# A change to a kernel

A Trainium2 kernel in raw Bass. Each change is traced through the code before it is run; then its result is given, and at the end why.

## The inputs

From the reference program:

~~~python
D_MODEL = 1024
BATCH = 1
SEQ = 2048
DEPTH = 1
CHUNK = 64
MIX_WIDTH = D_MODEL
ATTN_WIDTH = MIX_WIDTH // 2
HEAD_DIM = 64
N_Q_HEADS = ATTN_WIDTH // HEAD_DIM
N_KV_HEADS = 2
GQA_GROUP = N_Q_HEADS // N_KV_HEADS
WINDOW = 128
WINDOW_CHUNKS = WINDOW // CHUNK
ROPE_DIM = HEAD_DIM // 4
ROPE_THETA = 500000.0
HGRN_WIDTH = MIX_WIDTH - ATTN_WIDTH
HGRN_EXPAND = 128
HGRN_HEADS = HGRN_WIDTH // HGRN_EXPAND
HGRN_DK = HGRN_EXPAND
HGRN_DV = HGRN_WIDTH // HGRN_HEADS
D_FF = -(-8 * D_MODEL // (3 * 256)) * 256
RMS_EPS = 1e-6
NEG_INF = -1e30
Q_A = N_Q_HEADS * HEAD_DIM
KV_A = N_KV_HEADS * HEAD_DIM
IN_WIDTH = Q_A + 2 * KV_A + 4 * HGRN_WIDTH
SPLIT_POINTS = (Q_A, Q_A + KV_A, Q_A + 2 * KV_A, Q_A + 2 * KV_A + HGRN_WIDTH, Q_A + 2 * KV_A + 2 * HGRN_WIDTH, Q_A + 2 * KV_A + 3 * HGRN_WIDTH)
kernel_name = 'hymba_swa_sink_hgrn2_block'
_drawn_inputs = setup_inputs
def setup_inputs(seed: int = 0) -> dict:
    key = jax.random.key(seed)
    ks = jax.random.split(key, 12)
    def nrm(k, shape, scale):
        return jax.random.normal(k, shape, jnp.float32) * scale
    return {
        'x': nrm(ks[0], (BATCH, SEQ, D_MODEL), 1.0),
        'w_in': nrm(ks[1], (DEPTH, D_MODEL, IN_WIDTH), D_MODEL ** -0.5),
        'w_out': nrm(ks[2], (DEPTH, MIX_WIDTH, D_MODEL), MIX_WIDTH ** -0.5),
        'norm1_w': 1.0 + nrm(ks[3], (DEPTH, D_MODEL), 0.02),
        'norm2_w': 1.0 + nrm(ks[4], (DEPTH, D_MODEL), 0.02),
        'q_norm_w': 1.0 + nrm(ks[5], (DEPTH, HEAD_DIM), 0.02),
        'k_norm_w': 1.0 + nrm(ks[6], (DEPTH, HEAD_DIM), 0.02),
        'attn_sinks': nrm(ks[7], (DEPTH, N_Q_HEADS), 0.5),
        'hgrn_lb_logits': nrm(ks[8], (DEPTH + 1, HGRN_WIDTH), 0.5),
        'hgrn_gnorm_w': 1.0 + nrm(ks[9], (DEPTH, HGRN_DV), 0.02),
        'w_gate_up': nrm(ks[10], (DEPTH, D_MODEL, 2 * D_FF), D_MODEL ** -0.5),
        'w_down': nrm(ks[11], (DEPTH, D_FF, D_MODEL), D_FF ** -0.5),
    }
def setup_inputs(seed=0):
    import zlib
    import numpy as np
    out = dict(_drawn_inputs(seed))
    spreads = {}
    factors = {'norm1_w': 4.594,
     'norm2_w': 12.67,
     'q_norm_w': 8.0,
     'k_norm_w': 8.0,
     'attn_sinks': 8.0,
     'hgrn_gnorm_w': 5.866}
    for name, (base, spread) in spreads.items():
        noise = np.random.default_rng([zlib.crc32(name.encode()), seed]).standard_normal(out[name].shape)
        drawn = base * np.exp(spread * noise) if base else spread * noise
        out[name] = __import__('jax').numpy.asarray(drawn.astype(out[name].dtype))
    for name, factor in factors.items():
        out[name] = (out[name] * factor).astype(out[name].dtype)
    return out
~~~

## The kernel

This version passes the check below. Parts that the changes do not touch are left out, as marked.

~~~python
from contextlib import ExitStack
import numpy as np
import concourse.bass as bass
from concourse import mybir
F32 = mybir.dt.float32
F32R = mybir.dt.float32r
BF16 = mybir.dt.bfloat16
U32 = mybir.dt.uint32
ALU = mybir.AluOpType
ACT = mybir.ActivationFunctionType
AX = mybir.AxisListType
P = 128
SEQ, D = 2048, 1024
KT = D // P
CHUNK = 64
HD = 64
N_Q, N_KV = 8, 2
SLOTS = N_Q + N_KV
ROPE = HD // 4
HG = 4
D_FF = 2816
FT = D_FF // P
EPS = 1e-6
NEG = -1e30
TB = 512
NB = SEQ // TB
TT = TB // P
NC = TB // CHUNK
# ... lines 29 to 34 stand in the diff
NW = len(CHUNKS) + D // WC
FIRST_HEAD = {"F0": 0, "F1": 1, "F23": 2, "Q01": 0, "Q23": 2}
HALF_CHUNKS = [n for n, c in enumerate(CHUNKS) if c[2] < WC]
WHOLE_CHUNKS = [n for n in range(NW) if n not in HALF_CHUNKS]
def chunk_name(n):
    return CHUNKS[n][0] if n < len(CHUNKS) else f"WO{n - len(CHUNKS)}"
def chunk_groups(n):
    name = chunk_name(n)
    return CHUNKS[n][2] // P if name in FIRST_HEAD else TT
GROUPS_TO = [sum(chunk_groups(m) for m in range(n)) for n in range(NW + 1)]
N_GROUPS = GROUPS_TO[NW]
CHUNK_AT = {chunk_name(n): n for n in range(NW)}
def block_steps():
    at = {}
    def after(name, group, *steps):
        at.setdefault((name, group), []).extend(steps)
# ... lines 51 to 87 left out
    for n in range(NW):
        for g in range(chunk_groups(n)):
# ... lines 90 to 94 left out
            steps += at.pop((chunk_name(n), g), [])
            if g == 0 and chunk_groups(n) > 1:
                steps.append(("split", n + 1))
    assert not at, at
    return steps
STEPS = block_steps()
TR_KINDS = ("qT", "pt", "kt", "ds", "yt", "xT")
TR_USES = [s for s in STEPS if s[0] in TR_KINDS]
assert len(TR_USES) % 2 == 0
class Signal:
    def __init__(self, nc, ctx, name, per_pass, ahead=0):
        self.sem = ctx.enter_context(nc.semaphore(name))
        self.per_pass, self.ahead = per_pass, ahead
# ... lines 108 to 115 stand in the diff
        if at is None:
# ... lines 117 to 122 stand in the diff
            before_last()
        pe.matmul(out, stationary[0](k), moving[0](k), start=(k == 0), stop=False)
# ... lines 125 to 138 stand in the diff
    n1w = put("a_n1w", [P, KT], F32)
    gnw = put("a_gnw", [P, 1], F32)
    lb_in = put("a_lb_in", [P, 2, HG], F32)
# ... lines 142 to 144 left out
    neg_half = put("a_neg_half", [P, SLOTS], F32)
# ... lines 146 to 149 left out
    w_stage = [put(f"a_w_stage{s}", [P, KT, WC], F32) for s in range(2)]
    w_hi = [put(f"a_w_hi{s}", [P, KT, WC], F32R) for s in range(2)]
    w_lo = [put(f"a_w_lo{s}", [P, KT, WC], F32R) for s in range(2)]
# ... lines 153 to 156 left out
    arena = mem.at
# ... lines 158 to 162 left out
    x_res = [put(f"a_x_res{s}", [P, TT, WC], F32) for s in range(2)]
# ... lines 164 to 183 left out
    prob_at = mem.at
# ... lines 185 to 191 left out
    junk = put("a_junk", [P, D], BF16, at=prob_at)
    o_sq = put("a_o_sq", [P, TT, P], BF16)
    ss = put("a_ss", [P, TT], F32)
# ... lines 195 to 198 left out
    o_rs = put("a_o_rs", [P, TT], F32)
    top = put("a_top", [P, 2, 4], F32)
    neg_top = put("a_neg_top", [P, 2, 4], F32)
# ... lines 202 to 207 stand in the diff
    tr = [bank(f"a_tr{s}") for s in range(2)]
    sc = [bank(f"a_sc{s}") for s in range(2)]
    pvb = bank("a_pv")
    hb = bank("a_hb")
    consts_in = sem("consts_in")
# ... lines 213 to 220 left out
    ss_ready = signal("ss_ready", 1, 1)
    ms_ready = signal("ms_ready", 1, 1)
    x_rs_ready = signal("x_rs_ready", 1, 1)
    xn_ready = signal("xn_ready", 1, 1)
    h_hi_ready = signal("h_hi_ready", KT, KT)
# ... lines 226 to 259 left out
    o_rs_ready = signal("o_rs_ready", HG)
    hb_read = signal("hb_read", HG, 1)
    y_nat_ready = signal("y_nat_ready", HG)
# ... lines 263 to 268 stand in the diff
               "kt": (k_nat_ready, lambda s: s[1] + 1), "ds": (state_ready, lambda s: s[1] + 1),
               "yt": (yH_ready, lambda s: s[1] + 1), "xT": (hT_ready, lambda s: s[1] + 1)}
    pj_read = []
    counts = {}
    for n in range(NW):
        kind = chunk_name(n)[:2] if chunk_name(n)[:2] in ("KV", "QA", "WO") else chunk_name(n)[0]
        for g in range(chunk_groups(n)):
            counts[kind] = counts.get(kind, 0) + 1
            s = {"F": f_ready, "Q": q_ready, "G": g_ready, "KV": kv_ready, "QA": qa_ready, "I": i_ready,
                 "WO": res_done}[kind]
            pj_read.append((s, counts[kind]))
    blk = ctx.enter_context(nc.Block())
    @blk.sync
    def _(sp):
        def load(n):
            m = n % NW
            if m in HALF_CHUNKS:
                sp.dma_start(w_stage[n % 2][:, :, 0:P], dram["w_half"][HALF_CHUNKS.index(m)]).then_inc(w_loaded[n % 2], 16)
            else:
                sp.dma_start(w_stage[n % 2][:, :, :], dram["w_whole"][WHOLE_CHUNKS.index(m)]).then_inc(w_loaded[n % 2], 16)
        load(0)
        for name, tile in (("ident", ident), ("causal", causal), ("qk_weight", qk_weight), ("sink", sink),
                           ("n1w", n1w), ("gnw", gnw), ("lb", lb_in), ("not_start", None)):
            if tile is not None:
                sp.dma_start(tile[:], dram[name]).then_inc(consts_in, 16)
        with sp.Fori(0, NB) as b:
            for n in range(1, NW + 1):
                sp.wait_ge(w_lo_ready.sem, w_lo_ready.upto(b, max(n - 2, 0)))
                load(n)
    @blk.gpsimd
    def _(pool):
        def wait(sem, value):
            pool.wait_ge(sem, value)
            pool.sem_inc(pool_waited, 1)
        def load_block(b):
            pool.dma_start(x_in[:], dram["x_pad"][bass.ds(b, 1)].rearrange("o (t p) d -> p (o t) d", p=P)).then_inc(x_loaded, 16)
            pool.dma_start(rope[:], dram["rope"][bass.ds(b, 1)].rearrange("o p t c -> p (o t) c")).then_inc(rope_loaded, 16)
        load_block(0)
        pool.memset(neg_half[:], -0.5)
        pool.memset(ones_row[:], 1.0)
        pool.memset(penalty[:, 0:CHUNK], 0.0)
        pool.memset(penalty[:, CHUNK:P], NEG)
        pool.memset(kT[:], 0.0)
# ... lines 312 to 317 stand in the diff
        def power(out, in_, width, ready, done, value, shape=None):
            pool.drain()
            pool.wait_ge(ready.sem, value)
            pool.tensor_tensor(out, in_, neg_half[:, 0:width], ALU.pow).then_inc(done.sem, 1)
        pool.drain()
        power(x_rs[:], ss[:], TT, ms_ready, x_rs_ready, ms_ready.upto(-1, 1))
        x_cols = dram["x_pad"].rearrange("b (t p) (c n) -> b p t c n", p=P, n=WC)
        mid_cols = x_mid.rearrange("(b t p) (c n) -> b p t c n", b=NB, p=P, n=WC)
        with pool.Fori(0, NB) as b:
# ... lines 327 to 333 stand in the diff
                if kind == "vmix":
                    wait(kv_ready.sem, kv_ready.upto(b, TT))
                    pool.drain()
                    pool.tensor_copy(v_even[CHUNK:P, 0, :], v_even[CHUNK:P, TT, :])
                    pool.drain()
                    pool.tensor_copy(v_even[0:CHUNK, 0:TT, :], v_nat[0:CHUNK, :, :])
                    pool.drain()
# ... lines 341 to 344 left out
                elif kind == "sc" and step[1] == 1:
                    wait(sc_full.sem, sc_full.upto(b, 2))
                    pool.drain()
                    pool.memset(penalty[:, CHUNK:P], 0.0)
                elif kind == "xload":
                    wait(kT_full.sem, kT_full.upto(b, 1))
# ... lines 351 to 358 left out
                elif kind == "proj" and chunk_name(step[1]).startswith("WO") and step[2] == TT - 1:
                    c = step[1] - len(CHUNKS)
                    store_res(c)
                    wait(xr_stored[c % 2], b * 32 + 16 * (c // 2 + 1))
# ... lines 363 to 365 left out
    def _(act):
        def split(b, n):
# ... lines 368 to 372 left out
            cols = P if n % NW in HALF_CHUNKS else WC
            act.activation(w_hi[s][:, :, 0:cols], w_stage[s][:, :, 0:cols], ACT.Copy).then_inc(w_hi_ready.sem, 1)
        def square_x(b):
            act.wait_ge(x_loaded, b * 16 + 32)
            for t in range(TT):
                last = act.activation(junk[:], x_in[:, t, :], ACT.Square, accum_out=ss[:, t:t + 1])
                if t < TT - 1:
                    act.drain()
            last.then_inc(ss_ready.sem, 1)
        def evacuate_x(b, k, use):
            act.wait_ge(tr_full.sem, tr_full.upto(b, use + 1))
            act.activation(hT_hi[:, k, :], tr[use % 2][:], ACT.Copy, scale=n1w[:, k:k + 1]).then_inc(h_hi_ready.sem, 1)
        act.wait_ge(consts_in, 7 * 16)
# ... lines 386 to 391 left out
        with act.Fori(0, NB) as b:
# ... lines 393 to 398 left out
            for step in STEPS:
# ... lines 400 to 402 left out
                if kind == "split":
                    split(b, step[1])
                elif kind == "proj":
# ... lines 406 to 411 stand in the diff
                        act.activation(f_gate[FIRST_HEAD[name] + g][:], ps[:], ACT.Sigmoid).then_inc(f_ready.sem, 1)
                    elif name in FIRST_HEAD:
                        act.activation(q_h[FIRST_HEAD[name] + g][:], ps[:], ACT.Silu).then_inc(q_ready.sem, 1)
                    elif name[0] == "G":
                        c0 = WC * (name == "G23")
                        act.activation(g_nat[:, g, c0:c0 + WC], ps[:, 0:WC], ACT.Silu).then_inc(g_ready.sem, 1)
                    elif name == "KV":
                        act.activation(qk[:, g, N_Q:SLOTS, :], ps[:, 0:P].rearrange("p (s d) -> p s d", d=HD), ACT.Copy)
                        act.activation(v_nat[:, g, :], ps[:, P:2 * P], ACT.Copy).then_inc(kv_ready.sem, 1)
                    elif name[:2] == "QA":
                        half = int(name[2])
                        act.activation(qk[:, g, half:N_Q:2, :], ps[:, 0:WC].rearrange("p (s d) -> p s d", d=HD), ACT.Copy).then_inc(qa_ready.sem, 1)
                    else:
                        c0 = WC * (name == "I23")
                        act.activation(i_nat[:, g, c0:c0 + WC], ps[:, 0:WC], ACT.Copy).then_inc(i_ready.sem, 1)
# ... lines 427 to 432 left out
                elif kind == "hb":
# ... lines 434 to 439 left out
                    act.drain()
                    act.activation(t_a[:], t_a[:], ACT.Exp, scale=-1.0)
                    act.activation(t_b[:], t_b[:], ACT.Exp).then_inc(e_ready.sem, 1)
                elif kind == "qT":
                    j = step[1]
                    act.wait_ge(tr_full.sem, tr_full.upto(b, use + 1))
                    act.activation(qT[:, :, j, :], tr[use % 2][:].rearrange("p (c q) -> p c q", q=CHUNK), ACT.Copy).then_inc(qT_ready.sem, 1)
                elif kind == "kT":
# ... lines 448 to 450 left out
                    act.drain()
                    act.activation(kT[:], ps, ACT.Copy)
                    act.activation(kT_even[:, :, 0:CHUNK], ps[:, :, 0:CHUNK], ACT.Copy)
                    act.activation(kT_even[:, 1:TT, CHUNK:P], ps[:, 0:TT - 1, CHUNK:P], ACT.Copy).then_inc(kT_ready.sem, 1)
# ... lines 455 to 463 left out
                elif kind == "pt":
                    u = step[1]
                    act.wait_ge(tr_full.sem, tr_full.upto(b, use + 1))
                    act.activation(probT[u % 2][:].rearrange("p i c -> p (i c)"), tr[use % 2][:], ACT.Copy).then_inc(probT_ready.sem, 1)
                elif kind == "pv":
                    t = step[1]
                    act.wait_ge(pv_full.sem, pv_full.upto(b, t + 1))
                    act.activation(yA_hi[:, :, t * P:(t + 1) * P].rearrange("p j (c q) -> p j c q", c=2),
                                   pvb[:].rearrange("p (c j q) -> p j c q", c=2, j=4), ACT.Copy).then_inc(yA_hi_ready.sem, 1)
                elif kind == "kt":
                    h = step[1]
                    act.wait_ge(tr_full.sem, tr_full.upto(b, use + 1))
                    act.activation(k_nat[:].rearrange("p t c -> p (t c)"), tr[use % 2][:], ACT.Copy).then_inc(k_nat_ready.sem, 1)
# ... lines 477 to 482 left out
                elif kind == "yt":
                    h = step[1]
                    act.wait_ge(tr_full.sem, tr_full.upto(b, use + 1))
                    act.activation(yH_hi[h][:], tr[use % 2][:], ACT.Copy, scale=gnw[:, 0:1]).then_inc(yH_hi_ready.sem, 1)
# ... lines 487 to 493 left out
    def _(pe):
        def transpose_x(b, k, use, after=None):
            if k == 0:
                pe.wait_ge(xn_ready.sem, xn_ready.upto(b, 1))
            for t in range(TT):
                last = pe.transpose(tr[use % 2][:, t * P:(t + 1) * P], x_in[:, t, k * P:(k + 1) * P], ident[:])
            last.then_inc(tr_full.sem, 1)
        def bank_read(b, use):
            if use >= 2:
                read, index = tr_read[TR_USES[use - 2][0]]
# ... lines 504 to 511 left out
        with pe.Fori(0, NB) as b:
            use = 0
            pe.wait_ge(hT_ready.sem, hT_ready.upto(b, 0))
            for step in STEPS:
                kind = step[0]
                if kind == "proj":
                    n, g = step[1:]
                    name, at, s = chunk_name(n), GROUPS_TO[n] + g, n % 2
                    if g == 0:
                        pe.wait_ge(w_lo_ready.sem, w_lo_ready.upto(b, n))
                    read, index = pj_read[at - 2]
                    pe.wait_ge(read.sem, read.upto(b, index) if at >= 2 else res_done.upto(b, 0))
                    if name in FIRST_HEAD:
                        cols = slice(g * P, (g + 1) * P)
# ... lines 526 to 554 left out
                elif kind == "sc":
# ... lines 556 to 559 left out
                    for kv in range(N_KV):
# ... lines 561 to 563 left out
                        for cc in range(2):
                            keys = kT if cc else kT_even
                            for jj in range(2):
                                i = 2 * cc + jj
                                first = t == 0 and cc == 0
# ... lines 569 to 615 left out
                elif kind == "o":
# ... lines 617 to 619 left out
                    for t in range(TT):
                        cols = slice(t * P, (t + 1) * P)
                        pe.matmul(hb[:, cols], att_m[:, t, :], i_nat[:, t, h * P:(h + 1) * P], start=True, stop=True)
                        for cc in range(2):
                            at = t * P + cc * CHUNK
# ... lines 625 to 640 left out
    def _(dve):
        def split(b, n):
            s = n % 2
            cols = P if n % NW in HALF_CHUNKS else WC
# ... lines 645 to 680 left out
        with dve.Fori(0, NB) as b:
            use = 0
            for step in STEPS:
# ... lines 684 to 740 left out
                elif kind == "hc":
# ... lines 742 to 745 left out
                    dve.drain()
                    dve.tensor_tensor(f_gate[h][:], f_gate[h][:], t_a[:], ALU.mult)
                    dve.tensor_tensor(q_h[h][:], q_h[h][:], t_b[:], ALU.mult).then_inc(gates_ready.sem, 1)
                elif kind == "sm1":
# ... lines 750 to 752 left out
                    dve.drain()
                    dve.scalar_tensor_tensor(out=top[:, s, :], in0=top[:, s, :], scalar=HD ** -0.5, in1=sink[:, kv, :], op0=ALU.mult, op1=ALU.max)
                    dve.drain()
                    dve.tensor_scalar(neg_top[:, s, :], top[:, s, :], -1.0, None, ALU.mult)
                    dve.tensor_tensor(sink_less[:, s, :], sink[:, kv, :], top[:, s, :], ALU.subtract).then_inc(sink_less_ready.sem, 1)
                elif kind == "sm2":
# ... lines 759 to 761 left out
                    dve.drain()
                    dve.reciprocal(denom[:, s, :], denom[:, s, :])
                    dve.drain()
                    dve.tensor_tensor(prob[s][:], prob[s][:], denom[:, s, :, None].broadcast_to([P, 4, P]), ALU.mult).then_inc(prob_ready.sem, 1)
# ... lines 766 to 772 left out
                elif kind == "att":
                    h = step[1]
                    dve.wait_ge(att_full.sem, att_full.upto(b, h + 1))
                    dve.sem_inc(dve_waited, 1)
                    dve.copy_predicated(att_m[:], causal[:].broadcast_to([P, TT, P]), hb[:].rearrange("p (t c) -> p t c", c=P)).then_inc(att_ready.sem, 1)
                elif kind == "ds" and step[2] == 1:
# ... lines 779 to 781 left out
                    for c in range(NC):
                        dve.drain()
# ... lines 784 to 787 left out
                elif kind == "on1":
                    h = step[1]
                    dve.wait_ge(o_sq_ready.sem, o_sq_ready.upto(b, h + 1))
                    dve.tensor_scalar(o_ss[:], o_ss[:], 1.0 / P, EPS, ALU.mult, ALU.add).then_inc(o_ms_ready.sem, 1)
                elif kind == "on2":
                    h = step[1]
                    dve.wait_ge(o_rs_ready.sem, o_rs_ready.upto(b, h + 1))
                    dve.tensor_tensor(y_nat[:], hb[:].rearrange("p (t c) -> p t c", c=P), o_rs[:, :, None].broadcast_to([P, TT, P]), ALU.mult).then_inc(hb_read.sem, 1)
                elif kind == "on3":
                    h = step[1]
                    dve.drain()
                    dve.wait_ge(g_ready.sem, g_ready.upto(b, TT if h < 2 else 2 * TT))
                    dve.tensor_tensor(y_nat[:], y_nat[:], g_nat[:, :, h * P:(h + 1) * P], ALU.mult).then_inc(y_nat_ready.sem, 1)
# ... lines 801 to 806 left out
                elif kind == "n1b":
                    scale_x(b)
                elif kind == "xT":
# ... lines 810 to 824 stand in the diff
    gu_stage = [put(f"b_gu_stage{s}", [P, KT, 2 * P], F32) for s in range(2)]
    gu_hi = [put(f"b_gu_hi{s}", [P, KT, 2 * P], F32R) for s in range(2)]
    gu_lo = [put(f"b_gu_lo{s}", [P, KT, 2 * P], F32R) for s in range(2)]
    dn_stage = [put(f"b_dn_stage{s}", [P, D], F32) for s in range(2)]
    dn_hi = [put(f"b_dn_hi{s}", [P, D], F32R) for s in range(2)]
    dn_lo = [put(f"b_dn_lo{s}", [P, D], F32R) for s in range(2)]
# ... lines 831 to 854 stand in the diff
    h_ready = signal("b_h_ready", HT)
    gu_full = signal("gu_full", 4 * FT, 5)
# ... lines 857 to 904 stand in the diff
                act.activation(gu_hi[s][:], gu_stage[s][:], ACT.Copy).then_inc(gu_hi_ready.sem, 1)
            def split_dn(j, s):
# ... lines 907 to 959 stand in the diff
                    pe.matmul(wide[t % 2][:, cols], a_hi[s][:, rows], dn_hi[s][:, cols], start=True, stop=False)
# ... lines 961 to 991 stand in the diff
                dve.wait_ge(gu_hi_ready.sem, half * FT + (j + 1))
                low(gu_lo[s][:], gu_stage[s][:], gu_hi[s][:], gu_lo_ready)
# ... lines 994 to 1045 stand in the diff
    angle = np.arange(SEQ, dtype=np.float32)[:, None] * inv[None, :].astype(np.float32)
    c, s = np.cos(angle).astype(np.float32), np.sin(angle).astype(np.float32)
    table = np.concatenate([c, c, -s, s], axis=1).reshape(NB, TT, P, 4 * half).transpose(0, 2, 1, 3)
    return np.ascontiguousarray(np.concatenate([table, table[:1]]))
def laid_out(x, w_in, w_out, norm1_w, norm2_w, q_norm_w, k_norm_w, attn_sinks, hgrn_lb_logits, hgrn_gnorm_w,
# ... lines 1051 to 1054 left out
    heads = w_out[:N_Q * HD].reshape(2, 4, HD, D)
    rows = np.concatenate([heads.transpose(1, 0, 2, 3).reshape(N_Q * HD, D), w_out[N_Q * HD:]])
    whole = [by_k(w_in[:, c:c + n]) for _, c, n in CHUNKS if n == WC] + [by_k(rows[:, c:c + WC]) for c in range(0, D, WC)]
# ... lines 1058 to 1079 left out
def kernel(**inputs):
# ... lines 1081 to 1084 left out
    dram = {k: nc.dram_tensor(k, a.shape, mybir.dt.from_np(a.dtype), kind="ExternalInput").ap() for k, a in arrays.items()}
# ... lines 1086 to 1089 left out
~~~

## The check

Each version is built for the chip and then run in the instruction-level simulator with its race detector on. The run must end, and the outputs must be finite and agree with the reference within bounds. A version can fail by a data race, a semaphore race, a deadlock, NaN or inf, wrong values, a read of memory that it has not written, or a refusal by the build. The simulator fills memory that was never written with NaN and refuses most reads of bytes that still belong to an earlier tile.

## Change 1, to the kernel above

~~~diff
--- before.py
+++ after.py
@@ -29,6 +29,7 @@
 WC = 256
 TH = 1024
 HT = TH // P
+XN = 3
 CHUNKS = [("KV", 512, 256), ("QA0", 0, 256), ("QA1", 256, 256), ("F0", 1280, 128), ("F1", 1408, 128),
           ("Q01", 768, 256), ("I01", 1792, 256), ("G01", 2304, 256), ("F23", 1536, 256), ("Q23", 1024, 256),
           ("I23", 2048, 256), ("G23", 2560, 256)]
@@ -108,8 +109,8 @@
     def upto(self, n_pass, k):
         return n_pass * self.per_pass + (k + self.ahead)
 class Places:
-    def __init__(self, nc):
-        self.nc, self.at = nc, (nc.sbuf_base + 63) // 64 * 64
+    def __init__(self, nc, at=0):
+        self.nc, self.at = nc, at or (nc.sbuf_base + 63) // 64 * 64
     def put(self, name, shape, dt, at=None):
         size = int(np.prod(shape[1:])) * (2 if dt == BF16 else 4)
         offset = self.at if at is None else at
@@ -117,6 +118,12 @@
             self.at += (size + 31) // 32 * 32
             assert self.at <= self.nc.sbuf_usable_end, (name, self.at)
         return self.nc.alloc_sbuf_tensor_at(name, list(shape), dt, offset=offset)
+class Kept:
+    def __init__(self, nc):
+        mem = Places(nc)
+        self.ident = mem.put("ident", [P, P], F32)
+        self.mid_ms = mem.put("mid_ms", [P, NB * TT], F32)
+        self.end = mem.at
 def three_passes(pe, out, stationary, moving, before_last=None):
     for k in range(KT):
         if k == KT - 1 and before_last is not None:
@@ -125,14 +132,14 @@
         pe.matmul(out, stationary[0](k), moving[1](k), start=False, stop=False)
         last = pe.matmul(out, stationary[1](k), moving[0](k), start=False, stop=(k == KT - 1))
     return last
-def build_phase_a(nc, ctx, dram, x_mid):
+def build_phase_a(nc, ctx, dram, x_mid, kept):
     def sem(name):
         return ctx.enter_context(nc.semaphore(name))
     def signal(name, per_pass, ahead=0):
         return Signal(nc, ctx, name, per_pass, ahead)
-    mem = Places(nc)
+    ident, mid_ms = kept.ident, kept.mid_ms
+    mem = Places(nc, kept.end)
     put = mem.put
-    ident = put("a_ident", [P, P], F32)
     causal = put("a_causal", [P, 1, P], U32)
     qk_weight = put("a_qk_weight", [P, 2, HD], F32)
     sink = put("a_sink", [P, N_KV, 4], F32)
@@ -202,6 +209,9 @@
     sink_less = put("a_sink_less", [P, 2, 4], F32)
     sink_e = put("a_sink_e", [P, 2, 4], F32)
     denom = put("a_denom", [P, 2, 4], F32)
+    mid_ss = put("a_mid_ss", [P, TT, 4], F32)
+    mid_sum = put("a_mid_sum", [P, TT], F32)
+    mid_old = put("a_mid_old", [P, (NB - 1) * TT], F32)
     def bank(name):
         return ctx.enter_context(nc.psum_tensor(name, [P, 512], F32))
     pj = [bank(f"a_pj{s}") for s in range(2)]
@@ -263,6 +273,8 @@
     yH_hi_ready = signal("yH_hi_ready", HG)
     yH_ready = signal("yH_ready", HG)
     res_done = signal("res_done", 4 * TT, 1)
+    mid_squared = signal("mid_squared", 4 * TT)
+    mid_ready = signal("mid_ready", 1, 1)
     pool_waited, dve_waited = sem("pool_waited"), sem("dve_waited")
     pool_set, dve_set, act_set = sem("pool_set"), sem("dve_set"), sem("act_set")
     tr_read = {"qT": (qT_ready, lambda s: s[1] + 1), "pt": (probT_ready, lambda s: s[1] + 1),
@@ -312,6 +324,7 @@
         pool.memset(v_even[:], 0.0)
         pool.memset(carry[:], 0.0)
         pool.memset(att_m[:], 0.0)
+        pool.memset(mid_ms[:], 0.0)
         pool.memset(not_start[:], 1.0)
         pool.drain()
         pool.memset(not_start[:].rearrange("p (c s) -> p c s", s=CHUNK)[:, :, 0:1], 0.0).then_inc(pool_set, 1)
@@ -327,7 +340,7 @@
             def load_res(c, b=b):
                 pool.dma_start(x_res[c % 2][:], x_cols[bass.ds(b, 1), :, :, c, :].rearrange("o p t n -> p (o t) n")).then_inc(xr_loaded[c % 2], 16)
             def store_res(c, b=b):
-                wait(res_done.sem, res_done.upto(b, TT * (c + 1)))
+                wait(mid_squared.sem, mid_squared.upto(b, TT * (c + 1)))
                 pool.dma_start(mid_cols[bass.ds(b, 1), :, :, c, :].rearrange("o p t n -> p (o t) n"), x_res[c % 2][:]).then_inc(xr_stored[c % 2], 16)
             for step in STEPS:
                 kind = step[0]
@@ -406,6 +419,12 @@
                     n, g = step[1:]
                     name, ps = chunk_name(n), pj[(GROUPS_TO[n] + g) % 2]
                     if name.startswith("WO"):
+                        c = n - len(CHUNKS)
+                        if g == 0:
+                            act.drain()
+                        act.wait_ge(res_done.sem, res_done.upto(b, TT * c + g + 1))
+                        act.activation(junk[:, g * WC:(g + 1) * WC], x_res[c % 2][:, g, :], ACT.Square,
+                                       accum_out=mid_ss[:, g, c:c + 1]).then_inc(mid_squared.sem, 1)
                         continue
                     act.wait_ge(pj_full.sem, pj_full.upto(b, GROUPS_TO[n] + g + 1))
                     if name[0] == "F":
@@ -810,15 +829,22 @@
                     evacuate_x(b, step[1], use)
                 if kind in TR_KINDS:
                     use += 1
-def build_phase_b(nc, ctx, dram, x_mid, out):
+            dve.tensor_copy(mid_old[:], mid_ms[:, TT:])
+            dve.wait_ge(mid_squared.sem, mid_squared.upto(b, 4 * TT))
+            dve.tensor_reduce(mid_sum[:], mid_ss[:], AX.X, ALU.add)
+            dve.drain()
+            dve.tensor_copy(mid_ms[:, 0:(NB - 1) * TT], mid_old[:])
+            dve.tensor_scalar(mid_ms[:, (NB - 1) * TT:], mid_sum[:], 1.0 / D, EPS, ALU.mult, ALU.add).then_inc(mid_ready.sem, 1)
+def build_phase_b(nc, ctx, dram, x_mid, out, kept):
     def sem(name):
         return ctx.enter_context(nc.semaphore(name))
     def signal(name, per_pass, ahead=0):
         return Signal(nc, ctx, name, per_pass, ahead)
-    put = Places(nc).put
-    ident = put("b_ident", [P, P], F32)
+    ident, mid_ms = kept.ident, kept.mid_ms
+    put = Places(nc, kept.end).put
     n2w = put("b_n2w", [P, D], F32)
-    neg_half = put("b_neg_half", [P, 4], F32)
+    neg_half = put("b_neg_half", [P, HT], F32)
+    rs = put("b_rs", [P, NB * TT], F32)
     h_hi = put("b_h_hi", [P, KT, TH], F32R)
     h_lo = put("b_h_lo", [P, KT, TH], F32R)
     acc = put("b_acc", [P, HT, D], F32)
@@ -831,24 +857,23 @@
     a_hi = [put(f"b_a_hi{s}", [P, TH], F32R) for s in range(2)]
     a_lo = [put(f"b_a_lo{s}", [P, TH], F32R) for s in range(2)]
     silu = [put(f"b_silu{s}", [P, 512], F32) for s in range(2)]
-    a_full = [put(f"b_a_full{s}", [P, 512], F32) for s in range(2)]
-    xn = [put(f"b_xn{s}", [P, D], F32) for s in range(2)]
-    ss = put("b_ss", [P, HT], F32)
-    rs = put("b_rs", [P, HT], F32)
-    gu = [ctx.enter_context(nc.psum_tensor(f"b_gu{s}", [P, 512], F32)) for s in range(4)]
+    a_full = silu
+    xn = [put(f"b_xn{s}", [P, D], F32) for s in range(XN)]
+    gate_up = [ctx.enter_context(nc.psum_tensor(f"b_gate_up{s}", [P, D], F32)) for s in range(2)]
+    gu = [gate_up[g // 2][:, (g % 2) * 512:(g % 2 + 1) * 512] for g in range(4)]
     wide = [ctx.enter_context(nc.psum_tensor(f"b_wide{s}", [P, D], F32)) for s in range(2)]
-    consts_in, consts_set, pool_waited = sem("b_consts_in"), sem("b_consts_set"), sem("b_pool_waited")
+    n2w_in, consts_set, pool_waited = sem("b_n2w_in"), sem("b_consts_set"), sem("b_pool_waited")
+    rs_ready = sem("b_rs_ready")
     gu_loaded = [sem(f"gu_loaded{s}") for s in range(2)]
     dn_loaded = [sem(f"dn_loaded{s}") for s in range(2)]
+    first_xn_loaded = [sem(f"first_xn_loaded{s}") for s in range(XN)]
+    xn_loaded = [sem(f"xn_loaded{s}") for s in range(XN)]
     acc_loaded = [sem(f"acc_loaded{s}") for s in range(2)]
-    stored = sem("stored")
+    stored = [sem(f"stored{s}") for s in range(2)]
     gu_hi_ready = signal("gu_hi_ready", FT)
     gu_lo_ready = signal("gu_lo_ready", FT, 2)
     dn_hi_ready = signal("dn_hi_ready", FT)
     dn_lo_ready = signal("dn_lo_ready", FT, 2)
-    ss_ready = signal("b_ss_ready", 2)
-    ms_ready = signal("b_ms_ready", 2)
-    rs_ready = signal("b_rs_ready", 2)
     xn_ready = signal("b_xn_ready", HT)
     xT_full = signal("b_xT_full", HT)
     h_hi_ready = signal("b_h_hi_ready", HT)
@@ -857,48 +882,72 @@
     silu_ready = signal("silu_ready", 2 * FT, 2)
     a_full_ready = signal("a_full_ready", 2 * FT, 2)
     a_hi_ready = signal("a_hi_ready", 2 * FT)
-    a_ready = signal("a_ready", 2 * FT)
+    a_ready = signal("a_ready", 2 * FT, 2)
     dn_full = signal("dn_full", HT * FT, 17)
     acc_done = signal("acc_done", HT * FT, 2)
-    def tiles(eng, whole):
-        whole(0, 0, down=False)
+    def middle_tiles(eng, whole):
         with eng.Fori(0, (FT - 2) // 2) as i:
             whole(2 * i + 1, 1)
             whole(2 * i + 2, 0)
-        whole(FT - 1, 1)
+    def xT_bank(t):
+        return gate_up[t % 2 if t < 4 else 1][:]
+    mid = x_mid.rearrange("(h t p) d -> h p t d", h=2, p=P)
+    out_v = out.rearrange("(h t p) d -> h p t d", h=2, p=P)
+    def xn_slot(half, t):
+        return (half * HT + t) % XN
+    def load_xn(eng, half, t):
+        s = xn_slot(half, t)
+        eng.dma_start(xn[s][:], mid[half, :, t, :]).then_inc((first_xn_loaded if half * HT + t < XN else xn_loaded)[s], 16)
     blk = ctx.enter_context(nc.Block())
     @blk.sync
     def _(sp):
-        sp.dma_start(ident[:], dram["ident"]).then_inc(consts_in, 16)
-        sp.dma_start(n2w[:], dram["n2w"]).then_inc(consts_in, 16)
-        with sp.Fori(0, 2) as half:
+        load_xn(sp, 0, 0)
+        sp.dma_start(n2w[:], dram["n2w"]).then_inc(n2w_in, 16)
+        for t in range(1, XN):
+            load_xn(sp, 0, t)
+        for half in range(2):
             with sp.Fori(0, FT // 2) as i:
                 for s in range(2):
                     sp.wait_ge(gu_lo_ready.sem, half * FT + (2 * i + (s + 1)))
                     sp.dma_start(gu_stage[s][:], dram["w_gu"][bass.ds(2 * i + s, 1)].rearrange("o p k n -> p (o k) n")).then_inc(gu_loaded[s], 16)
                     sp.wait_ge(dn_lo_ready.sem, half * FT + (2 * i + (s + 1)))
                     sp.dma_start(dn_stage[s][:], dram["w_dn"][bass.ds(2 * i + s, 1)].rearrange("o p n -> p (o n)")).then_inc(dn_loaded[s], 16)
-    mid = x_mid.rearrange("(h q t p) d -> h q p t d", h=2, q=2, p=P)
-    out_v = out.rearrange("(h q t p) d -> h q p t d", h=2, q=2, p=P)
     @blk.gpsimd
     def _(pool):
         pool.memset(neg_half[:], -0.5).then_inc(consts_set, 1)
         pool.wait_ge(consts_set, 1)
-        with pool.Fori(0, 2) as half:
-            for q in range(2):
-                pool.dma_start(acc[:, 4 * q:4 * q + 4, :], mid[bass.ds(half, 1), q].rearrange("o p t d -> p (o t) d")).then_inc(acc_loaded[q], 16)
-            for q in range(2):
-                pool.drain()
-                pool.wait_ge(ms_ready.sem, ms_ready.upto(half, q + 1))
-                pool.tensor_tensor(rs[:, 4 * q:4 * q + 4], ss[:, 4 * q:4 * q + 4], neg_half[:], ALU.pow).then_inc(rs_ready.sem, 1)
-            for q in range(2):
-                pool.wait_ge(acc_done.sem, acc_done.upto(half, HT * (FT - 1) + 4 * q + 4))
-                pool.sem_inc(pool_waited, 1)
-                pool.dma_start(out_v[bass.ds(half, 1), q].rearrange("o p t d -> p (o t) d"), acc[:, 4 * q:4 * q + 4, :]).then_inc(stored, 16)
-            pool.wait_ge(stored, half * 32 + 32)
+        for first, last in ((0, 2), (2, HT), (HT, 2 * HT)):
+            pool.tensor_tensor(rs[:, first:last], mid_ms[:, first:last], neg_half[:, 0:last - first], ALU.pow).then_inc(rs_ready, 1)
+        def load_more_xn(half, t):
+            pool.wait_ge(xT_full.sem, xT_full.upto(half, t + 1))
+            load_xn(pool, half, t + XN)
+        def load_acc(half, q):
+            if half:
+                pool.wait_ge(stored[q], 64 * half)
+            pool.dma_start(acc[:, 4 * q:4 * q + 4, :], mid[half, :, 4 * q:4 * q + 4, :]).then_inc(acc_loaded[q], 16)
+        def store(half, t):
+            pool.wait_ge(acc_done.sem, acc_done.upto(half, HT * (FT - 1) + t + 1))
+            pool.dma_start(out_v[half, :, t, :], acc[:, t, :]).then_inc(stored[t // 4], 16)
+        for half in range(2):
+            for t in range(XN):
+                if half:
+                    pool.wait_ge(xT_full.sem, xT_full.upto(half, t + 1 - XN))
+                    load_xn(pool, half, t)
+            for t in range(HT):
+                if t + XN < HT:
+                    load_more_xn(half, t)
+                if half:
+                    store(half - 1, t)
+                if t == HT // 2:
+                    load_acc(half, 0)
+            load_acc(half, 1)
+        for t in range(HT):
+            store(1, t)
+        for q in range(2):
+            pool.wait_ge(stored[q], 128)
     @blk.scalar
     def _(act):
-        with act.Fori(0, 2) as half:
+        for half in range(2):
             def split_gu(j, s):
                 act.wait_ge(gu_loaded[s], half * (8 * FT) + (j - s) * 8 + 16)
                 act.wait_ge(gu_full.sem, half * (4 * FT) + (j * 4 + 1))
@@ -907,53 +956,59 @@
                 act.wait_ge(dn_loaded[s], half * (8 * FT) + (j - s) * 8 + 16)
                 act.wait_ge(dn_full.sem, half * (HT * FT) + (j * HT + 1))
                 act.activation(dn_hi[s][:], dn_stage[s][:], ACT.Copy).then_inc(dn_hi_ready.sem, 1)
-            for t in range(HT):
-                if t % 4 == 0:
-                    act.wait_ge(acc_loaded[t // 4], half * 16 + 16)
-                if t % 4 == 0 and t:
-                    pass
-                last = act.activation(silu[0][:].bitcast(BF16), acc[:, t, :], ACT.Square, accum_out=ss[:, t:t + 1])
-                if t % 4 == 3:
-                    last.then_inc(ss_ready.sem, 1)
-                act.drain()
-            split_gu(0, 0)
-            for t in range(HT):
+            def h_high(t):
                 act.wait_ge(xT_full.sem, xT_full.upto(half, t + 1))
-                act.activation(h_hi[:, :, t * P:(t + 1) * P], wide[t % 2][:].rearrange("p (k c) -> p k c", c=P), ACT.Copy).then_inc(h_hi_ready.sem, 1)
-            def whole(j, s, down=True):
-                static_last = isinstance(j, int) and j == FT - 1
-                if not static_last:
+                act.activation(h_hi[:, :, t * P:(t + 1) * P], xT_bank(t).rearrange("p (k c) -> p k c", c=P), ACT.Copy).then_inc(h_hi_ready.sem, 1)
+            def gate_silu(j, tb):
+                act.wait_ge(gu_full.sem, gu_full.upto(half, 0) + (j * 4 + (2 * tb + 1)))
+                act.wait_ge(a_ready.sem, half * (2 * FT) + (j * 2 + (tb + 1)))
+                act.activation(silu[tb][:], gu[2 * tb], ACT.Silu).then_inc(silu_ready.sem, 1)
+            def a_high(j, s, tb):
+                act.wait_ge(a_full_ready.sem, a_full_ready.upto(half, 0) + (j * 2 + (tb + 1)))
+                act.activation(a_hi[s][:, tb * 512:(tb + 1) * 512], a_full[tb][:], ACT.Copy).then_inc(a_hi_ready.sem, 1)
+            def whole(j, s):
+                if not (isinstance(j, int) and half * FT + j == 2 * FT - 1):
                     split_gu(j + 1, 1 - s)
                 for tb in range(2):
-                    act.wait_ge(gu_full.sem, gu_full.upto(half, 0) + (j * 4 + (2 * tb + 1)))
-                    act.wait_ge(a_full_ready.sem, a_full_ready.upto(half, 0) + (j * 2 + (tb - 1)))
-                    act.activation(silu[tb][:], gu[2 * tb][:], ACT.Silu).then_inc(silu_ready.sem, 1)
+                    gate_silu(j, tb)
                     if tb == 0:
                         split_dn(j, s)
-                    act.wait_ge(a_full_ready.sem, a_full_ready.upto(half, 0) + (j * 2 + (tb + 1)))
-                    act.activation(a_hi[s][:, tb * 512:(tb + 1) * 512], a_full[tb][:], ACT.Copy).then_inc(a_hi_ready.sem, 1)
-            tiles(act, whole)
+                    a_high(j, s, tb)
+            if half == 0:
+                split_gu(0, 0)
+            for t in range(5):
+                h_high(t)
+            split_gu(1, 1)
+            h_high(5)
+            gate_silu(0, 0)
+            h_high(6)
+            h_high(7)
+            split_dn(0, 0)
+            a_high(0, 0, 0)
+            gate_silu(0, 1)
+            a_high(0, 0, 1)
+            middle_tiles(act, whole)
+            whole(FT - 1, 1)
     @blk.tensor
     def _(pe):
         pe.sem_inc(gu_full.sem, 5)
         pe.sem_inc(dn_full.sem, 17)
-        pe.wait_ge(consts_in, 32)
-        with pe.Fori(0, 2) as half:
-            for t in range(HT):
+        for half in range(2):
+            def transpose_x(t):
                 pe.wait_ge(xn_ready.sem, xn_ready.upto(half, t + 1))
                 if t >= 2:
-                    pe.wait_ge(h_ready.sem, h_ready.upto(half, t - 1))
-                else:
-                    pe.wait_ge(acc_done.sem, acc_done.upto(half, 0))
+                    pe.wait_ge(h_ready.sem, h_ready.upto(half, t - 1 if t < 4 else t))
+                elif half:
+                    pe.wait_ge(a_full_ready.sem, a_full_ready.upto(half, t - 1))
                 for k in range(KT):
-                    last = pe.transpose(wide[t % 2][:, k * P:(k + 1) * P], xn[t % 2][:, k * P:(k + 1) * P], ident[:])
+                    last = pe.transpose(xT_bank(t)[:, k * P:(k + 1) * P], xn[xn_slot(half, t)][:, k * P:(k + 1) * P], ident[:])
                 last.then_inc(xT_full.sem, 1)
-            pe.wait_ge(h_ready.sem, h_ready.upto(half, HT))
-            def down(j, s, t):
+            def down(of_half, j, s, t):
+                if t % 4 == 0:
+                    pe.wait_ge(a_ready.sem, of_half * (2 * FT) + (j * 2 + (t // 4 + 3)))
                 if t == 0:
-                    pe.wait_ge(a_ready.sem, half * (2 * FT) + (j * 2 + 2))
-                    pe.wait_ge(dn_lo_ready.sem, half * FT + (j + 3))
-                pe.wait_ge(acc_done.sem, half * (HT * FT) + (j * HT + (t + 1)))
+                    pe.wait_ge(dn_lo_ready.sem, of_half * FT + (j + 3))
+                pe.wait_ge(acc_done.sem, of_half * (HT * FT) + (j * HT + (t + 1)))
                 rows = slice(t * P, (t + 1) * P)
                 for n in range(2):
                     cols = slice(n * 512, (n + 1) * 512)
@@ -961,31 +1016,44 @@
                     pe.matmul(wide[t % 2][:, cols], a_hi[s][:, rows], dn_lo[s][:, cols], start=False, stop=False)
                     last = pe.matmul(wide[t % 2][:, cols], a_lo[s][:, rows], dn_hi[s][:, cols], start=False, stop=True)
                 last.then_inc(dn_full.sem, 1)
-            def whole(j, s, down_before=True, **kw):
-                with_down = kw.get("down", True)
-                pe.wait_ge(gu_lo_ready.sem, half * FT + (j + 3))
+            def gate_or_up(j, s, g):
+                if g == 0:
+                    pe.wait_ge(gu_lo_ready.sem, half * FT + (j + 3))
+                tb, up = g // 2, g % 2
+                read = a_full_ready if up else silu_ready
+                pe.wait_ge(read.sem, half * (2 * FT) + (j * 2 + (tb + 1)))
+                cols = slice(up * P, (up + 1) * P)
+                toks = slice(tb * 512, (tb + 1) * 512)
+                last = three_passes(pe, gu[g],
+                                    (lambda k: gu_hi[s][:, k, cols], lambda k: gu_lo[s][:, k, cols]),
+                                    (lambda k: h_hi[:, k, toks], lambda k: h_lo[:, k, toks]))
+                last.then_inc(gu_full.sem, 1)
+            def whole(j, s):
                 for g in range(4):
-                    tb, up = g // 2, g % 2
-                    read = a_full_ready if up else silu_ready
-                    pe.wait_ge(read.sem, half * (2 * FT) + (j * 2 + (tb + 1)))
-                    cols = slice(up * P, (up + 1) * P)
-                    toks = slice(tb * 512, (tb + 1) * 512)
-                    last = three_passes(pe, gu[g][:],
-                                        (lambda k: gu_hi[s][:, k, cols], lambda k: gu_lo[s][:, k, cols]),
-                                        (lambda k: h_hi[:, k, toks], lambda k: h_lo[:, k, toks]))
-                    last.then_inc(gu_full.sem, 1)
-                    if with_down:
-                        down(j - 1, 1 - s, 2 * g)
-                        down(j - 1, 1 - s, 2 * g + 1)
-            tiles(pe, whole)
+                    gate_or_up(j, s, g)
+                    for t in (2 * g, 2 * g + 1):
+                        down(half, j - 1, 1 - s, t)
             for t in range(HT):
-                down(FT - 1, (FT - 1) % 2, t)
+                transpose_x(t)
+                if half:
+                    down(half - 1, FT - 1, 1, t)
+                if t in (4, 5):
+                    if t == 4:
+                        pe.wait_ge(h_ready.sem, h_ready.upto(half, 4))
+                    gate_or_up(0, 0, t - 4)
+            pe.wait_ge(h_ready.sem, h_ready.upto(half, HT))
+            gate_or_up(0, 0, 2)
+            gate_or_up(0, 0, 3)
+            middle_tiles(pe, whole)
+            whole(FT - 1, 1)
+        for t in range(HT):
+            down(1, FT - 1, 1, t)
     @blk.vector
     def _(dve):
-        for s, n in ((gu_lo_ready, 2), (dn_lo_ready, 2), (acc_done, 2), (silu_ready, 2), (a_full_ready, 2)):
+        for s, n in ((gu_lo_ready, 2), (dn_lo_ready, 2), (acc_done, 2), (silu_ready, 2), (a_full_ready, 2), (a_ready, 2)):
             dve.sem_inc(s.sem, n)
-        dve.wait_ge(consts_in, 32)
-        with dve.Fori(0, 2) as half:
+        dve.wait_ge(n2w_in, 16)
+        for half in range(2):
             def low(out, full, hi, ready):
                 dve.tensor_tensor(out, full, hi.bitcast(F32), ALU.subtract).then_inc(ready.sem, 1)
             def split_gu(j, s):
@@ -994,52 +1062,76 @@
             def split_dn(j, s):
                 dve.wait_ge(dn_hi_ready.sem, half * FT + (j + 1))
                 low(dn_lo[s][:], dn_stage[s][:], dn_hi[s][:], dn_lo_ready)
-            def scaled(t):
-                dve.scalar_tensor_tensor(out=xn[t % 2][:], in0=acc[:, t, :], scalar=rs[:, t:t + 1], in1=n2w[:], op0=ALU.mult, op1=ALU.mult).then_inc(xn_ready.sem, 1)
+            def scaled(of_half, t):
+                if of_half == 0 and t in (0, 2) or of_half and t == 0:
+                    dve.wait_ge(rs_ready, 3 if of_half else 1 + t // 2)
+                at, slot = of_half * HT + t, xn_slot(of_half, t)
+                if at < XN:
+                    dve.wait_ge(first_xn_loaded[slot], 16)
+                else:
+                    dve.wait_ge(xn_loaded[slot], 16 * (at // XN))
+                dve.scalar_tensor_tensor(out=xn[slot][:], in0=xn[slot][:], scalar=rs[:, at:at + 1], in1=n2w[:], op0=ALU.mult, op1=ALU.mult).then_inc(xn_ready.sem, 1)
             def h_low(t):
                 dve.wait_ge(h_hi_ready.sem, h_hi_ready.upto(half, t + 1))
-                low(h_lo[:, :, t * P:(t + 1) * P], wide[t % 2][:].rearrange("p (k c) -> p k c", c=P), h_hi[:, :, t * P:(t + 1) * P], h_ready)
-            for q in range(2):
-                dve.wait_ge(ss_ready.sem, ss_ready.upto(half, q + 1))
-                dve.tensor_scalar(ss[:, 4 * q:4 * q + 4], ss[:, 4 * q:4 * q + 4], 1.0 / D, EPS, ALU.mult, ALU.add).then_inc(ms_ready.sem, 1)
-            split_gu(0, 0)
-            for t in range(HT):
+                low(h_lo[:, :, t * P:(t + 1) * P], xT_bank(t).rearrange("p (k c) -> p k c", c=P), h_hi[:, :, t * P:(t + 1) * P], h_ready)
+            def add(of_half, j, t):
                 if t % 4 == 0:
-                    dve.wait_ge(rs_ready.sem, rs_ready.upto(half, t // 4 + 1))
-                scaled(t)
-                if t >= 1:
-                    h_low(t - 1)
-            h_low(HT - 1)
-            def add(j, t):
-                dve.wait_ge(dn_full.sem, half * (HT * FT) + (j * HT + (t + 18)))
+                    dve.wait_ge(acc_loaded[t // 4], 16 * (of_half + 1))
+                dve.wait_ge(dn_full.sem, of_half * (HT * FT) + (j * HT + (t + 18)))
                 dve.tensor_tensor(acc[:, t, :], acc[:, t, :], wide[t % 2][:], ALU.add).then_inc(acc_done.sem, 1)
-            def whole(j, s, down=True):
-                if not (isinstance(j, int) and j == FT - 1):
+            def a_product(j, tb):
+                dve.wait_ge(gu_full.sem, half * (4 * FT) + (j * 4 + (2 * tb + 2 + 5)))
+                dve.wait_ge(silu_ready.sem, half * (2 * FT) + (j * 2 + (tb + 3)))
+                dve.tensor_tensor(a_full[tb][:], silu[tb][:], gu[2 * tb + 1], ALU.mult).then_inc(a_full_ready.sem, 1)
+            def a_low(j, s, tb):
+                dve.wait_ge(a_hi_ready.sem, half * (2 * FT) + (j * 2 + (tb + 1)))
+                low(a_lo[s][:, tb * 512:(tb + 1) * 512], a_full[tb][:], a_hi[s][:, tb * 512:(tb + 1) * 512], a_ready)
+            def whole(j, s, at_end=None):
+                if not (isinstance(j, int) and half * FT + j == 2 * FT - 1):
                     split_gu(j + 1, 1 - s)
                 for tb in range(2):
-                    if down:
-                        add(j - 1, 4 * tb)
-                        add(j - 1, 4 * tb + 1)
-                    dve.wait_ge(gu_full.sem, half * (4 * FT) + (j * 4 + (2 * tb + 2 + 5)))
-                    dve.wait_ge(silu_ready.sem, half * (2 * FT) + (j * 2 + (tb + 3)))
-                    dve.tensor_tensor(a_full[tb][:], silu[tb][:], gu[2 * tb + 1][:], ALU.mult).then_inc(a_full_ready.sem, 1)
+                    add(half, j - 1, 4 * tb)
+                    add(half, j - 1, 4 * tb + 1)
+                    a_product(j, tb)
                     if tb == 0:
                         split_dn(j, s)
-                    if down:
-                        add(j - 1, 4 * tb + 2)
-                    dve.wait_ge(a_hi_ready.sem, half * (2 * FT) + (j * 2 + (tb + 1)))
-                    low(a_lo[s][:, tb * 512:(tb + 1) * 512], a_full[tb][:], a_hi[s][:, tb * 512:(tb + 1) * 512], a_ready)
-                    if down:
-                        add(j - 1, 4 * tb + 3)
-            tiles(dve, whole)
+                    add(half, j - 1, 4 * tb + 2)
+                    a_low(j, s, tb)
+                    add(half, j - 1, 4 * tb + 3)
+                    if tb == 0 and at_end is not None:
+                        at_end()
+            if half == 0:
+                for t in range(XN):
+                    scaled(0, t)
+                split_gu(0, 0)
             for t in range(HT):
-                add(FT - 1, t)
+                h_low(t)
+                if half:
+                    add(half - 1, FT - 1, t)
+                if t + XN < HT:
+                    scaled(half, t + XN)
+                if t == 4:
+                    split_gu(1, 1)
+                if t == 5:
+                    a_product(0, 0)
+            split_dn(0, 0)
+            a_low(0, 0, 0)
+            a_product(0, 1)
+            a_low(0, 0, 1)
+            middle_tiles(dve, whole)
+            def scale_next():
+                for t in range(XN):
+                    scaled(1, t)
+            whole(FT - 1, 1, None if half else scale_next)
+        for t in range(HT):
+            add(1, FT - 1, t)
 def build(nc, dram, out):
     x_mid = nc.dram_tensor("x_mid", [SEQ, D], F32, kind="Internal").ap()
+    kept = Kept(nc)
     with ExitStack() as ctx:
-        build_phase_a(nc, ctx, dram, x_mid)
+        build_phase_a(nc, ctx, dram, x_mid, kept)
     with ExitStack() as ctx:
-        build_phase_b(nc, ctx, dram, x_mid, out)
+        build_phase_b(nc, ctx, dram, x_mid, out, kept)
 def rope_table():
     half = ROPE // 2
     inv = np.float32(500000.0) ** (-np.arange(half, dtype=np.float32) * np.float32(2.0) / np.float32(ROPE))
~~~

### Trace

1. Hunks in order.
- `XN = 3`; `Places` takes a start; `Kept` holds `ident` and `mid_ms` [P,16] across both phases.
- Phase A: new `mid_ss` [P,4,4], `mid_sum`, `mid_old`; signals `mid_squared` (16 per pass) and `mid_ready` (1, ahead 1).
- Pool zeroes `mid_ms`; `store_res` waits on `mid_squared`.
- ACT squares `x_res` into `junk`, accumulating into `mid_ss`.
- DVE block tail: shift `mid_ms`, reduce `mid_ss`, increment `mid_ready`.
- Phase B: `rs` [P,16], `a_full = silu`, three `xn`, PSUM `gate_up` pair replaces four `gu`; new load and store semaphores; `a_ready` ahead 2.
- SP, Pool, ACT, PE, DVE: half loop unrolled, transposes into `xT_bank`, last `down`/`add` moved into the next half.
- `build` passes `kept`.

2. Space. Phase B adds one `xn` (4 KiB) and drops `a_full` (2 × 2 KiB). Phase A adds 64 + 64 + 32 + 64 = 224 bytes; its total cannot be formed from the printed lines. PSUM in phase B: 2×2 + 2×2 = 8 banks.

3. ACT square, read side. Before reading `x_res[c % 2][:, g, :]` ACT waits `res_done.upto(b, TT*c+g+1)`; b=0, c=0, g=0 gives 2, the preset 1 plus one residual add. `store_res` waits `mid_squared` 16b+4(c+1), which implies the old `res_done` value. The printed step then waits `xr_stored`; the reload of `x_res` that follows is left out.

4. `junk`. It sits `at=prob_at`. Four slices of 256 bf16 fill 1024 columns. `act.drain()` at `g == 0` separates chunk c from chunk c−1 on the same slices and from earlier ACT users. What else lies at `prob_at`, and where `square_x` falls in `STEPS`, is left out.

5. `mid_ss` across blocks. Writer: ACT, every WO group. Reader: `dve.tensor_reduce(mid_sum[:], mid_ss[:], ...)` after `mid_squared` ≥ 16(b+1), so 16, 32, 48, 64. `mid_ready` is incremented, but no printed line waits on it. Is ACT's write in block b+1 ordered behind the reduce of block b? It waits `res_done.upto(b+1, 1)`, raised by a DVE add issued after the reduce and after `dve.drain()`. The `res_done` wait closes it.

6. `mid_ms` shift. Block b: `tensor_copy(mid_old, mid_ms[:, 4:])`, reduce, drain, then writes to `mid_ms[:, 0:12]` and `[:, 12:16]`, disjoint. The drain orders both reads of `mid_old` and `mid_sum`. Block b+1's first copy reads `mid_ms` and rewrites `mid_old`; the loop body's drains ("hc", "sm1", "on3") lie between. After four blocks columns 4b..4b+3 hold block b, and column `half*8+t` matches tile t of `mid`. The zero memset precedes `pool.drain()` and `pool_set`; DVE's wait on `pool_set` is left out. The reduce of block b+1 rewrites `mid_sum` after those same drains.

7. `rs`. Pool waits `consts_set` ≥ 1, then three `pow` over columns 0:2, 2:8, 8:16, widths ≤ 8 = `neg_half`. `scaled` waits `rs_ready` 1 at t=0, 2 at t=2, 3 at half 1. One engine increments, values 1, 2, 3 cover the columns. `mid_ms` and `ident` cross the block boundary, as `x_mid` does; no printed line orders `mid_ms` other than the end of the block.

8. `xn` slots, `at % 3`. at=0..2 use `first_xn_loaded` ≥ 16; at=3 waits `xn_loaded[0]` ≥ 16, at=8 slot 2 ≥ 32, at=15 slot 0 ≥ 80. Load of at waits `xT_full` ≥ at−2: `load_more_xn` gives 8h+t+1 for at=8h+t+3; half 1, t=0 gives 6 for at=8. Transpose at−3 is done, so one DMA per slot is in flight.

9. `xT_bank`. t=0,2 use `gate_up[0]`; t=1,3..7 use `gate_up[1]`. Waits on `h_ready`: t=2 → 1, t=3 → 2, t=4 → 4, t=7 → 7; each covers the previous reader, and `h_low` follows `h_high` through `h_hi_ready`. `gate_or_up(0,0,0)` follows `h_ready` ≥ 4, g=2 follows ≥ 8. Half 1, t=0: `a_full_ready.upto(1,-1)` = 45, the 43rd product (j=21, tb=0); t=1: 46, tb=1. The product follows the silu, so both banks are free. `h_hi` rewrites in half 1 follow `xT_full`, after PE's earlier matmuls, which complete in order per the Trainium skill's TensorE page.

10. `a_full = silu`. `gate_silu(j, tb)` waits `a_ready` ≥ 44h+2j+tb+1; minus preset 2 this is `a_low(j−1, tb)`, the last reader of `silu[tb]`. j=0 needs 1 and 2, met by the preset. `down` waits 2j+3 and 2j+4, `a_low(j,0)` and `(j,1)`. `a_high(j,s)` overwrites `a_hi[s]`, read by `down(j−2)`, which PE issues before `gu(j)`; covered by `gu_full`.

11. Weights across halves. `split_gu(22, 0)` in half 0: ACT waits `gu_loaded[0]` ≥ 192, the 12th load. SP issues it after `gu_lo_ready` ≥ 23 (tile 20) and after `dn_lo_ready` ≥ 22 (tile 19) for dn tile 21; both come earlier. `gu_full` ≥ 89 is tile 20 complete. `split_gu(1,1)` half 1: ≥ 192, `gu_full` ≥ 93 (tile 21). `split_dn(0,0)` half 1: `dn_full` ≥ 177, 160 real, `down(19)` plus: 160 = tiles 0..19; correction, slot 0 was last read by `down(20)`, count 168. With preset 17 the formula j·8+1 gives (j−2)·8, so tiles 0..j−3 only. For j=2: value 17, zero downs required. `split_dn(j)` follows `gate_silu(j,0)`, which waits for `gu(j,0)`; PE issues all `down(j−2)` in `whole(j−1)`, before it. In half 1, `down(20)` sits in `whole(21)`, before the transposes. That wait closes it.

12. `acc`. `add` waits `acc_loaded` 16(h+1). `store(0,t)` waits `acc_done` ≥ 168+t+3, `add(0,21,t)`. `load_acc(1,0)` at t=4 waits `stored[0]` ≥ 64, all four stores. `load_acc(1,1)` likewise; final 128. `wide` reuse: `down` waits `acc_done` ≥ index+1, the add two back.

13. Deadlock at the half boundary. Pool: loads at=8..10 need `xT_full` 6..8, long met; `scale_next` runs. PE: transpose(1,0) needs product(21,0), transpose(1,1) product(21,1), both before DVE's `h_low(0)`. Pool `load_more_xn(1,t)` needs transpose t; `store(0,t)` needs `add(0,21,t)`, which precedes `scaled(1,t+3)`, whose load was issued before that store. ACT at t=5: `gate_silu(0,0)` needs `gu(0,0,0)`, issued after transpose 4; `a_product(0,0)` needs g=1, after transpose 5, and `h_low(5)` precedes it, releasing transpose 6. `scaled(6)`, `scaled(7)` come at t=3, 4. ACT `split_gu(1,1)` needs its load, and `gu_full` ≥ 5 or 93, already met. No cycle appears.

14. DVE neighbours. `scaled` rewrites `xn` in place behind its DMA wait. `add(0,21,t)` follows `add(0,20,t)` through `acc_done` → `down` → `dn_full`: `down(21,t)` waits for the add two back, later than `add(20,t)`.

15. Weighing. No printed line gives a certain fault. The riskiest new access is ACT's rewrite of `mid_ss` against the previous block's reduce, unguarded by `mid_ready`, closed by the `res_done` wait. Remaining risk lies in `junk` at `prob_at` and phase A space, both decided by omitted lines. The forecast is a pass.

Verdict before the run: it passes the check (chance of passing: 66 in 100).

### Result

The version passed the check.

## Why change 1 passed

A near version failed with a data race:

~~~text
PsumBankConflict: PSUM bank conflict (core 0): PE WRITE(b_gate_up1) and the earlier Activation READ(b_gate_up1) both use PSUM bank 2, partitions 0-31, and nothing orders them: the earlier instruction is Activation instruction #787 and engine PE is only synchronized with Activation instructions through #786.
Prior Instruction I-3651 : ACT Activation wait:S[b_xT_full]>=4 out=[dt.float32r@b_h_hi_3459_set+384:[[8192, 128], [1024, 8], [1, 128]]] in=[dt.float32@b_gate_up1_set:[[1024, 128], [1, 1024]], 0, 1, 0] func=ActivationFunctionType.Copy  update:S[b_h_hi_ready]++1
[cut]
~~~

From that version to this one:

~~~diff
--- before.py
+++ after.py
@@ -998,5 +998,5 @@
                 pe.wait_ge(xn_ready.sem, xn_ready.upto(half, t + 1))
                 if t >= 2:
-                    pe.wait_ge(h_ready.sem, h_ready.upto(half, t - 1 if t < 5 else t))
+                    pe.wait_ge(h_ready.sem, h_ready.upto(half, t - 1 if t < 4 else t))
                 elif half:
                     pe.wait_ge(a_full_ready.sem, a_full_ready.upto(half, t - 1))
~~~

The tightest place is the reuse of `gate_up[1]` by the phase B transposes. `xT_bank` returns `gate_up[t % 2 if t < 4 else 1]`, so tiles 1, 3, 4, 5, 6, 7 share it: t=2 and t=3 reuse the tensor of tile t−2, but from t=4 on the previous user is tile t−1. The wait `h_ready.upto(half, t - 1 if t < 4 else t)` matches that: at t=4, half 0, it asks for 4, which is `h_low(3)`, and `h_low(3)` waits on `h_hi_ready` ≥ 4, so ACT's copy in `h_high(3)` has also finished.

The near version had `t < 5`, so transpose 4 waited for 3, only `h_low(2)`. The message names the earlier instruction as ACT's Copy with `b_xT_full`>=4 into `b_h_hi` at +384 = 3 × 128, which is `h_high(3)`, against a PE write to `b_gate_up1`. That write is transpose 4, the only PE write to that tensor between transpose 3 and PE's wait for `h_ready` ≥ 4. The explicit `h_ready.upto(half, 4)` at `t == 4` comes after `transpose_x(4)` and cannot help.

The rule is in the message and in the Trainium skill's page "PSUM — Partial Sum Buffer": two engines on one bank and quadrant must be ordered by a semaphore, or reads can return wrong data. Neither version's chip behaviour was run.

The trace in hindsight. Step 9 decided it: `h_ready` waits of 1, 2, 4 and 7 at t=2, 3, 4, 7, each covering the previous reader, recount correctly. Step 15 ranked the `mid_ss` rewrite as riskiest; the near version broke at step 9's wait instead.

Step 11 recounts correctly: for j=2, `j * HT + 1` gives 17, met by the preset, so the `dn_full` wait is one tile short of `down(j−2)`, and the `gu_full` wait in `gate_silu(j, 0)` closes the gap, as the step says. 

Steps 3, 4, 6 and 7 rested on left-out lines or the block end. The pass settles phase A space and, for the simulator, `junk` at `prob_at` and `mid_ms` crossing phases.

To carry over. When a change maps tiles onto shared PSUM tensors with an irregular rule such as `t % 2 if t < 4 else 1`, list the previous user of the bank for each tile and check that the writer's wait covers that user; here its offset switches at t=4, as the mapping does.
